# A change to a kernel

A Trainium2 kernel in raw Bass. Each change is traced through the code before it is run; then its result is given, and at the end why.

## The inputs

From the reference program:

~~~python
D_MODEL = 1024
BATCH = 1
SEQ = 256
DEPTH = 1
DEC_BATCH = 8
DEC_SEQ = 1
PAST_LEN = 2048
PAGE_SIZE = 128
N_META = 16
RET_HEADS = 4
RET_DK = 128
RET_DV = 256
RET_QK = RET_HEADS * RET_DK
RET_V = RET_HEADS * RET_DV
CHUNK = 128
LEAD_PAD = (-N_META) % CHUNK
ROPE_BASE = 10000.0
POOL_WINDOWS = (2, 4, 8, 16)
POOL_GROUPS = 4
POOL_GROUP_DIM = D_MODEL // 8
POOL_WIDTH = POOL_GROUPS * POOL_GROUP_DIM
POOL_BUF = max(POOL_WINDOWS) - 1
N_EXPERTS = 32
TOP_K = 4
D_FF = D_MODEL
SWIGLU_LIMIT = 7.0
SWIGLU_ALPHA = 1.702
MOE_BLOCK = 128
EPS = 1e-6
IN_WIDTHS = (RET_QK, RET_QK, RET_V, RET_V, POOL_WIDTH, D_MODEL, D_MODEL)
IN_TOTAL = sum(IN_WIDTHS)
IN_SPLITS = tuple(int(s) for s in np.cumsum(IN_WIDTHS)[:-1])
kernel_name = "gated_retention_pool_moe_step"
_drawn_inputs = setup_inputs
def setup_inputs(seed: int = 0) -> dict:
    key = jax.random.key(seed)
    ks = jax.random.split(key, 24)
    f32 = jnp.float32
    nrm = lambda k, shape, s: jax.random.normal(k, shape, f32) * s
    return {
        "x_prompt": nrm(ks[0], (BATCH, SEQ, D_MODEL), 1.0),
        "x_sample": nrm(ks[1], (DEC_BATCH, DEC_SEQ, D_MODEL), 1.0),
        "state_ret": nrm(ks[2], (DEPTH, DEC_BATCH, RET_HEADS, RET_DK, RET_DV), 0.5),
        "state_pool": nrm(ks[3], (DEPTH, DEC_BATCH, POOL_BUF, POOL_WIDTH), 1.0),
        "meta_tokens": nrm(ks[4], (N_META, D_MODEL), 1.0),
        "norm_mix": 1.0 + nrm(ks[5], (DEPTH, D_MODEL), 0.05),
        "w_in": nrm(ks[6], (DEPTH, D_MODEL, IN_TOTAL), D_MODEL ** -0.5),
        "ret_gn": 1.0 + nrm(ks[7], (DEPTH, RET_V), 0.05),
        "pool_w": nrm(ks[8], (DEPTH, POOL_GROUPS, POOL_GROUP_DIM, POOL_GROUP_DIM), POOL_GROUP_DIM ** -0.5),
        "pool_scale": 1.0 + nrm(ks[9], (DEPTH, POOL_WIDTH), 0.05),
        "w_ret_branch": nrm(ks[10], (DEPTH, RET_V, D_MODEL), RET_V ** -0.5),
        "w_pool_branch": nrm(ks[11], (DEPTH, POOL_WIDTH, D_MODEL), POOL_WIDTH ** -0.5),
        "w_out": nrm(ks[12], (DEPTH, D_MODEL, D_MODEL), D_MODEL ** -0.5),
        "norm_ffn": 1.0 + nrm(ks[13], (DEPTH, D_MODEL), 0.05),
        "w_router": nrm(ks[14], (DEPTH, D_MODEL, N_EXPERTS), D_MODEL ** -0.5),
        "b_router": nrm(ks[15], (DEPTH, N_EXPERTS), 0.01),
        "w_gate_up": nrm(ks[16], (DEPTH, N_EXPERTS, D_MODEL, 2 * D_FF), D_MODEL ** -0.5),
        "b_gate_up": nrm(ks[17], (DEPTH, N_EXPERTS, 2 * D_FF), 0.02),
        "w_down": nrm(ks[18], (DEPTH, N_EXPERTS, D_FF, D_MODEL), D_FF ** -0.5),
        "b_down": nrm(ks[19], (DEPTH, N_EXPERTS, D_MODEL), 0.02),
        "norm_final": 1.0 + nrm(ks[20], (D_MODEL,), 0.05),
    }
def setup_inputs(seed=0):
    import zlib
    import numpy as np
    out = dict(_drawn_inputs(seed))
    spreads = {}
    factors = {'b_gate_up': 5.648, 'b_down': 6.54}
    for name, (base, spread) in spreads.items():
        noise = np.random.default_rng([zlib.crc32(name.encode()), seed]).standard_normal(out[name].shape)
        drawn = base * np.exp(spread * noise) if base else spread * noise
        out[name] = __import__('jax').numpy.asarray(drawn.astype(out[name].dtype))
    for name, factor in factors.items():
        out[name] = (out[name] * factor).astype(out[name].dtype)
    return out
~~~

## The kernel

This version passes the check below. Parts that the changes do not touch are left out, as marked.

~~~python
from contextlib import ExitStack
import numpy as np
import concourse.bass as bass
from concourse import mybir
F32 = mybir.dt.float32
F32R = mybir.dt.float32r
I32 = mybir.dt.int32
U32 = mybir.dt.uint32
ALU = mybir.AluOpType
ACT = mybir.ActivationFunctionType
AX = mybir.AxisListType
P = 128
D = 1024
KD = D // P
NPR, NS, NM = 256, 8, 16
NT = NPR + NS
NA = NT + NM
H, DK, DV = 4, 128, 256
PG = 4
WINDOWS = (2, 4, 8, 16)
PBUF = 15
NE = 32
TOPK = 4
CAP = 64
NPASS = -(-NT // CAP)
NPAIR = NE // 2
# ... lines 27 to 32 left out
RING = 8
RING_EARLY = 6
KC = KD // 2
HEAD = [(0, "gu", k) for k in range(KC)] + [(1, "gu", k) for k in range(KC)]
DOWN = [(0, "dn", q) for q in range(KC)]
BODY = [(0, "gu", k) for k in range(KC)] + DOWN + [(1, "gu", k) for k in range(KC)]
# ... lines 39 to 44 stand in the diff
PROJ = [*range(8, 16), *range(4, 8), *range(0, 4), *range(24, 28), *range(16, 24), *range(28, 36), *range(36, 44)]
N_IN = len(PROJ)
T_POOL, T_YB, T_YA, T_OUT, T_END = 44, 48, 56, 64, 72
AUX_BANKS = {}
# ... lines 49 to 74 left out
    last = 0
# ... lines 76 to 82 left out
C_PB = N_IN // 2
C_RET, C_OUT = C_PB + 2, C_PB + 6
def last_tile(i):
    kind, c = CHUNKS[i]
    return {"in": c + 1, "pb": T_YB + 4 * c + 3, "ret": T_YA + 2 * c + 1, "out": T_OUT + 2 * c + 1}[kind]
# ... lines 88 to 94 stand in the diff
    _o += _w
N_CONST = _o + (-_o) % 4
EARLY = CONST["before"][0]
N_KEPT = CONST["cos"][0]
def constants():
    c = np.zeros((P, N_CONST), np.float32)
    def put(name, v):
        o, w = CONST[name]
        c[:, o:o + w] = v
# ... lines 104 to 121 left out
    meta, of_row = np.zeros((P, 1), np.float32), np.zeros((P, NS), np.float32)
    for h in range(H):
        meta[32 * h + NS:32 * h + NS + NM, 0] = np.exp((NM - 1 - np.arange(NM, dtype=np.float32)) * g[h])
# ... lines 125 to 130 stand in the diff
    return np.log1p(-np.exp2(np.float32(-5.0) - np.arange(H, dtype=np.float32))).astype(np.float32)
CHUNK_DEC = [float(np.exp(np.float32(P) * g)) for g in log_decay()]
STEP_DEC = [float(np.exp(g)) for g in log_decay()]
def build(nc, ins, outs):
# ... lines 135 to 137 left out
    with ExitStack() as ctx:
        def sem(name):
            return ctx.enter_context(nc.semaphore(name))
# ... lines 141 to 143 left out
        def msb(name, n):
            return sb(name, n, F32, mixer_only)
        ring = sb("ring", RING_EARLY * SLOT)
        def slot(s):
            if s < RING_EARLY:
                return ring[:, s * SLOT:(s + 1) * SLOT]
            return late_ring[:, (s - RING_EARLY) * SLOT:(s - RING_EARLY + 1) * SLOT]
# ... lines 151 to 160 left out
        rope_x = in_ring(2 * NA).rearrange("p (s t) -> p s t", s=2)
        rope_y = in_ring(2 * NA).rearrange("p (s t) -> p s t", s=2)
# ... lines 163 to 168 left out
        consts = sb("consts", N_KEPT)
        def const(name):
            o, w = CONST[name]
            return consts[:, o:o + w] if o < N_KEPT else mix_consts[:, o - N_KEPT:o - N_KEPT + w]
        ident, ones = const("ident"), const("ones")
        z_T = sb("z_T", KD * NT).rearrange("p (k t) -> p k t", k=KD)
        y_T = z_T
# ... lines 176 to 191 left out
        ffn_pairs = small[:, 128:136]
# ... lines 193 to 197 left out
        place = sb("place", 3 * (NE + 2)).rearrange("p (t e) -> p t e", t=3)
# ... lines 199 to 225 left out
        qd_all = msb("qd", 2 * H * P)
        qd = qd_all.rearrange("p (c h i) -> p c h i", c=2, h=H)
        match = qd_all[:, 0:3 * TOPK * NE].rearrange("p (t j e) -> p t j e", t=3, j=TOPK)
# ... lines 229 to 234 stand in the diff
        mixer_only.close()
        late_ring = sb("late_ring", (RING - RING_EARLY) * SLOT)
        x_T = sb("x_T", KD * P).rearrange("p (k j c) -> p k j c", k=KD, j=2)
        act_T = sb("act_T", 2 * KD * CAP).rearrange("p (j k c) -> p j k c", j=2, k=KD)
# ... lines 239 to 241 left out
        one_hot, pair_hot, gated = (sb(n, 3 * P).rearrange("p (t j c) -> p t j c", t=3, j=2)
# ... lines 243 to 247 left out
        hot_T, hot_last = (sb(n, NT, F32R) for n in ("hot_T", "hot_last"))
        slot_gates = sb("slot_gates", 4)
        slot_gate, slot_gate_last = (slot_gates[:, i:i + 1] for i in range(2))
# ... lines 251 to 253 left out
        act_last = out_sq.rearrange("p (j k c) -> p j k c", j=2, k=KD)
        psum = ctx.enter_context(nc.psum_tensor("psum", [P, 8, 512], F32))
# ... lines 256 to 259 left out
        Y_HALVES = [(n, t) for n in range(2) for t in (0, 1, 2)]
# ... lines 261 to 266 left out
        expert_in = [sem(f"expert_in{s}") for s in range(RING)]
# ... lines 268 to 270 left out
        params_turned, params_ready, x_turned, u_ready, kept = (
            sem(n) for n in ("params_turned", "params_ready", "x_turned", "u_ready", "kept"))
        tile_done, act_took, dve_took = sem("tile_done"), sem("act_took"), sem("dve_took")
        aux_done, aux_took, roped = sem("aux_done"), sem("aux_took"), sem("roped")
        pooled_ready, k_only_ready, k_meta_ready, few_cleared = (
            sem(n) for n in ("pooled_ready", "k_only_ready", "k_meta_ready", "few_cleared"))
        outer_read, o_s_ready, ret_out = sem("outer_read"), sem("o_s_ready"), sem("ret_out")
        spread_ready, spread_rooted = sem("spread_ready"), sem("spread_rooted")
        zeroed = sem("zeroed")
# ... lines 280 to 285 stand in the diff
        dve_step, act_step, pool_step = sem("dve_step"), sem("act_step"), sem("pool_step")
        used, half_done = sem("used"), sem("half_done")
        one_hot_ready, pair_hot_ready, gated_ready, gathered, x_ready = (
            sem(n) for n in ("one_hot_ready", "pair_hot_ready", "gated_ready", "gathered", "x_ready"))
        raw_ready, hidden_turned, hidden_took, silu_ready, act_ready = (
            sem(n) for n in ("raw_ready", "hidden_turned", "hidden_took", "silu_ready", "act_ready"))
        gate_biased, gate_clipped, up_clipped = sem("gate_biased"), sem("gate_clipped"), sem("up_clipped")
        down_half, out_ready, out_split, hot_ready = (sem(n) for n in ("down_half", "out_ready", "out_split", "hot_ready"))
        gates_turned, g_T_ready, g_b_ready, scattered, y_added = (
# ... lines 295 to 301 stand in the diff
            sem(n) for n in ("y_full", "y_sq", "y_summed", "y_weighted", "y_rms", "y_rstd", "y_ready", "y_s_ready"))
        class Steps:
# ... lines 304 to 316 left out
        TILES = ((0, P), (P, P), (2 * P, NS))
        gu_w = ins["w_gate_up"].rearrange("l e (k p i) f -> (l e) p k (i f)", p=P, i=2)
        dn_w = ins["w_down"].rearrange("l e (k p i) f -> (l e) p k (i f)", p=P, i=4)
        def chunk_slot(chunks, c, b=0):
            return (c if chunks is HEAD else len(HEAD) + b * len(BODY) + c) % RING
        def chunk_number(r, chunks, p, c):
            if chunks is HEAD:
                return PASS * r + c
            return PASS * r + len(BODY) * (p - 1) + len(HEAD) + c
        def chunk_there(r, chunks, p, c, b=0):
            before = c if chunks is HEAD else len(HEAD) + b * len(BODY) + c
# ... lines 328 to 331 left out
        def load_chunk(sp, chunks, p, c, b=0):
            j, part, k = chunks[c]
            s = chunk_slot(chunks, c, b)
            if part == "gu":
                e = 2 * (0 if chunks is HEAD else p) + j
                src = gu_w[bass.ds(e, 1), :, k, :].rearrange("a p f -> p (a f)")
# ... lines 338 to 352 stand in the diff
            w_in = ins["w_in"].rearrange("l (k p) n -> p (l k) n", p=P)
            w_pb = ins["w_pool_branch"].rearrange("l (k p) n -> p (l k) n", p=P)
            w_ret = ins["w_ret_branch"].rearrange("l (k p) n -> p (l k) n", p=P)
            w_out = ins["w_out"].rearrange("l (k p) n -> p (l k) n", p=P)
            for t in range(2):
                sp.dma_start(tok[:, t, :], x_prompt[0, t * P:(t + 1) * P, :]).then_inc(x_in[t], 16)
            sp.wait_ge(cleared, 2)
            sp.dma_start(tok[0:NS, 2, :], x_sample.rearrange("b s d -> (b s) d")).then_inc(x_in[2], 16)
# ... lines 361 to 393 left out
            sp.wait_ge(dve_took, T_OUT - T_YB)
            for s in range(RING_EARLY, RING):
                load_chunk(sp, HEAD, None, s)
            for s in range(2):
                sp.wait_ge(tile_done, last_tile(len(CHUNKS) - MIX_SLOTS + 2 * s + 1) + 1)
# ... lines 399 to 405 stand in the diff
            with sp.Fori(1, NPAIR - 1, 2) as p:
                for b in range(2):
                    stream(0, BODY, p + b, b)
            sp.wait_ge(passes_ready, 1)
            passes = sp.value_load(passes_i[0:1, 0:1], min_val=1, max_val=NPASS)
# ... lines 411 to 507 left out
        def _(pe):
# ... lines 509 to 583 left out
            def read_state(b):
                pe.wait_ge(aux_took, AUX_AT[("outer", b)] + 1)
                for h in range(H):
# ... lines 587 to 600 stand in the diff
                              stop=final and t == 2)
# ... lines 602 to 611 left out
            pe.transpose(psum[:, 1, 0:28], rows[0:28, 0:P], ident[0:28, 0:28]).then_inc(params_turned, 1)
# ... lines 613 to 617 left out
            for n in range(T_END):
                if n >= 3:
# ... lines 620 to 626 stand in the diff
                elif n < T_YB:
                    width, nk = NT, 1
# ... lines 629 to 632 left out
                    mm(o[:, 0:NT], pool_w[:, g], pooled[:, g], start=True, stop=True).then_inc(tile_done, 1)
                    continue
                elif n < T_YA:
                    d = n - T_YB
                    i, cols, x, width, nk = C_PB + d // 4, (d % 4) * P, pooled, NT, PG
# ... lines 638 to 640 left out
                else:
                    d = n - (T_YA if n < T_OUT else T_OUT)
                    i = (C_RET if n < T_OUT else C_OUT) + d // 2
                    cols, width, nk = (d % 2) * P, NT, KD
# ... lines 645 to 648 left out
                    if n == T_OUT:
                        pe.wait_ge(dve_took, T_OUT - T_YB)
# ... lines 651 to 656 left out
                for k in range(nk):
# ... lines 658 to 675 stand in the diff
                for d in range(KD):
                    last = pe.transpose(banks((4, 6, 0)[t], 2)[0:n, d * P:(d + 1) * P], y_T[:, d, c0:c0 + n], ident)
# ... lines 678 to 683 left out
            before = const("before")
# ... lines 685 to 693 left out
            def use_gate_up(r, chunks, p, c, j, half, b=0):
                k = chunks[c][2]
                e = 2 * p + j
# ... lines 697 to 703 stand in the diff
                for i, n in order[2 * half:2 * half + 2]:
                    x = x_T[:, 2 * k + i, 1 - j]
                    gate, up = (slot(s)[:, i * UNIT + a + n * 512:i * UNIT + a + (n + 1) * 512] for a in (0, D))
                    first, final = k == 0 and i == 0, k == KC - 1 and i == 1
# ... lines 708 to 713 left out
            def down_rows(slots, hidden, h, i, n):
                for j in range(2):
                    w = slot(slots[j])[:, i * D + n * 512:i * D + (n + 1) * 512]
                    last = mm(psum[j * CAP:(j + 1) * CAP, 4 + n], hidden[:, j, 4 * h + i], w, start=h == 0 and i == 0,
                              stop=h == 1 and i == 3)
                if h == 1 and i == 3 and n == 0:
                    last.then_inc(down_half, 1)
                return last
            def down_there(r, chunks, p, c, b=0):
                slots = [chunk_slot(chunks, c + j, b) for j in range(2)]
                for j in range(2):
                    pe.wait_ge(expert_in[slots[j]], chunk_there(r, chunks, p, c + j, b))
                return slots
            def use_down(r, chunks, p, c, b=0):
                slots = down_there(r, chunks, p, c, b)
                h = chunks[c][2] // 2
                order = [(i, n) for n in range(2) for i in range(4)] if h else [(i, n) for i in range(4)
                                                                              for n in range(2)]
# ... lines 732 to 753 stand in the diff
                        pe.wait_ge(raw_ready, 2 * NE * r + 4 * p + 2 * j + 1 + m // 4)
                    f0 = m // 4 * 4 * P + m % 4
                    last = pe.transpose(psum[:, 6 + m // 4, (m % 4) * P:(m % 4 + 1) * P],
                                        h_raw[:, j, f0:f0 - m % 4 + 4 * P:4], ident)
                last.then_inc(hidden_turned, 1)
            def gather(r, g, half, bank):
                if half == 0:
                    pe.wait_ge(one_hot_ready, GATHERS * r + g + 1)
                for k in range(4 * half, 4 * half + 4):
                    d0 = k // 2 * 2 * P + k % 2
                    for t in range(3):
                        last = mm(psum[:, bank + half, (k % 4) * P:(k % 4 + 1) * P],
                                  normed[:, t, d0:d0 - k % 2 + 2 * P:2],
                                  one_hot[:, t].rearrange("p j c -> p (j c)"), start=t == 0, stop=t == 2)
                last.then_inc(gathered, 1)
# ... lines 769 to 773 left out
            def turn_gated(r, p, bank):
                pe.wait_ge(gated_ready, NPAIR * r + p + 1)
                for t in range(3):
                    last = pe.transpose(psum[:, bank, t * P:(t + 1) * P], gated[:, t].rearrange("p j c -> p (j c)"), ident)
                last.then_inc(gated_turned, 1)
# ... lines 779 to 793 left out
            def top_up(n, t, hot, final):
                c0, rows_n = TILES[t]
                o, c = y_tok(t)[0:rows_n, n * 512:(n + 1) * 512], slice(n * 512, (n + 1) * 512)
                mm(o, hot[:, c0:c0 + rows_n], out_hi[:, c], start=False, stop=False)
                return mm(o, hot[:, c0:c0 + rows_n], out_lo[:, c], start=False, stop=final)
# ... lines 799 to 809 left out
            def one_pass(r, known=None):
# ... lines 811 to 865 stand in the diff
                    for half in range(2):
                        use_gate_up(r, LAST, p, c, 0, half)
                    if 1 <= c < 3:
                        gather(r, p + 1, c - 1, 2)
                    if c == 0:
                        pe.wait_ge(y_added, ADDS * r + KD * p + 1)
                        turn_hidden(r, p - 1, 1)
                pe.wait_ge(x_ready, 2 * GATHERS * r + 2 * GATHERS)
                for c in range(KC, 2 * KC):
                    for half in range(2):
                        use_gate_up(r, LAST, p, c, 1, half)
                    if c == KC:
                        pe.wait_ge(hidden_took, NE * r + 2 * p)
                        turn_hidden(r, p, 0)
                        turn_gated(r, p - 1, 4)
                    if c == KC + 2:
                        turn_gated(r, p, 5)
# ... lines 883 to 902 stand in the diff
                with pe.Fori(0, NPASS - 1) as past:
                    r = past + 1
                    with pe.If(passes > r):
                        pe.wait_ge(out_split, 2 * NPAIR * r + 1)
                        for n, t in Y_HALVES:
                            last = top_up(n, t, hot_last, True)
                        last.then_inc(y_whole, 1)
# ... lines 910 to 917 left out
        def _(act_e):
# ... lines 919 to 934 left out
            for n in range(T_YB):
                act_e.wait_ge(tile_done, n + 1)
                ps = psum[:, n % 3]
                if n < K0:
                    if n >= 2:
                        act_e.wait_ge(aux_done, AUX_AT[("v", n - 2)] + 1)
                    last = nc.scalar.copy(v_T[:, n % 2], ps[:, 0:NA])
                elif n < P0:
# ... lines 943 to 951 stand in the diff
                    nc.scalar.copy(p_s[:, g], ps[:, NPR:NT])
                    last = nc.scalar.copy(p_ext[:, g, NM:], ps[:, 0:NPR])
# ... lines 954 to 967 left out
                if n in ROOT_AFTER:
                    i = ROOT_AFTER[n]
                    heads = 1 if i == 2 else H
                    act_e.wait_ge(spread_ready, i + 1)
# ... lines 972 to 977 stand in the diff
            act_e.wait_ge(rstd_ready, 2)
            for t, (_, n) in enumerate(TILES):
                act_e.wait_ge(y_turned, t + 1)
                A(normed[0:n, t], banks((4, 6, 0)[t], 2)[0:n], ACT.Copy, scale=rstd[0:n, t:t + 1]).then_inc(xn_ready, 1)
            def exponents():
                act_e.wait_ge(neg_ready, 1)
                for t, (_, n) in enumerate(TILES):
                    A(expd[0:n, t], logits[0:n, t], ACT.Exp, bias=neg_top[0:n, t:t + 1]).then_inc(exp_ready, 1)
# ... lines 986 to 997 left out
            def take_down(r, p, last, gate):
                act_e.wait_ge(down_half, NPAIR * r + p + 1)
                act_e.wait_ge(g_T_ready, NPAIR * r + p + 1)
                A(out_hi[:, 0:512], psum[:, 4], ACT.Copy, scale=gate).then_inc(out_ready, 1)
                act_e.wait_ge(used, last + 1)
                A(out_hi[:, 512:D], psum[:, 5], ACT.Copy, scale=gate).then_inc(out_ready, 1)
# ... lines 1004 to 1060 left out
        def _(dve):
# ... lines 1062 to 1146 left out
            for k in range(KD):
                dve.wait_ge(kept, k + 1)
                V.scalar_tensor_tensor(u_T[:, k], x_kept[:, k], norm_mix[:, k:k + 1], rstd_row, ALU.mult,
                                       ALU.mult).then_inc(u_ready, 1)
            for n in range(T_OUT):
                if K0 <= n < P0:
                    j = n - K0
                    dve.wait_ge(act_took, n + 1)
# ... lines 1155 to 1163 stand in the diff
                    else:
                        h = j - H
# ... lines 1166 to 1225 left out
            step.wait()
            V.tensor_reduce(chosen[:, :, :], match.rearrange("p t j e -> p t e j"), AX.X, ALU.add).then_inc(
# ... lines 1228 to 1234 stand in the diff
                                 psum[:, 2, 0:3 * NE].rearrange("p (t e) -> p t e", t=3), ALU.add))
            step.wait()
            iota = const("iota").rearrange("p (t j c) -> p t j c", t=1, j=1).broadcast_to([P, 3, 2, CAP])
            def same_place(out, c0):
# ... lines 1239 to 1246 stand in the diff
                    dve.wait_ge(gathered, 2 * GATHERS * r + 2 * g + 1 + half)
                    V.tensor_tensor(x_T[:, k].rearrange("p k j c -> p k (j c)"),
# ... lines 1249 to 1275 stand in the diff
            step(V.tensor_scalar(beyond, const("passes")[0:1], most, None, ALU.is_lt))
            step.wait()
# ... lines 1278 to 1290 left out
            V.tensor_tensor(gates[:, :, :], gates[:, :, :],
                            gate_rec.rearrange("p (t a) -> p t a", a=1).broadcast_to([P, 3, NE]),
                            ALU.mult).then_inc(gates_ready, 1)
# ... lines 1294 to 1299 stand in the diff
            def choose(r, g):
                dve.wait_ge(gathered, 2 * GATHERS * r + 2 * g)
                same_place(one_hot, 2 * g).then_inc(one_hot_ready, 1)
            def take_down(r, p, gate):
                for n in range(2):
                    c = slice(n * 512, (n + 1) * 512)
                    dve.wait_ge(out_ready, 2 * NPAIR * r + 2 * p + 1 + n)
                    V.scalar_tensor_tensor(out_lo[:, c], psum[:, 4 + n], gate, out_hi[:, c].bitcast(F32), ALU.mult,
                                           ALU.subtract).then_inc(out_split, 1)
            def take_hot(r, p, hot):
                dve.wait_ge(g_T_ready, NPAIR * r + p + 1)
                V.tensor_scalar(hot[:, :], g_T[:, :], 0.0, None, ALU.is_gt).then_inc(hot_ready, 1)
            def gate_pair(r, p):
                same_place(pair_hot, 2 * p + 1).then_inc(pair_hot_ready, 1)
                dve.wait_ge(pair_hot_ready, NPAIR * r + p + 1)
                V.tensor_tensor(gated, pair_hot, gates_s[:, :, bass.ds(2 * p, 2)].rearrange(
                    "p t (j c) -> p t j c", c=1).broadcast_to([P, 3, 2, CAP]), ALU.mult).then_inc(gated_ready, 1)
# ... lines 1317 to 1326 left out
            def after_silu(r, p, j, hidden):
                n = NE * r + 2 * p + j
                dve.wait_ge(up_clipped, n + 1)
                dve.wait_ge(silu_ready, n + 1)
                V.scalar_tensor_tensor(hidden[:, j], hu, 1.0, hs, ALU.add, ALU.mult).then_inc(act_ready, 1)
            def add_scattered(r, n):
                for d in range(KD):
                    dve.wait_ge(scattered, ADDS * r + KD * n + d + 1)
                    V.tensor_tensor(y_T[:, d], y_T[:, d], psum[:, 6 + d % 2, 0:NT], ALU.add).then_inc(y_added, 1)
            def load_passes():
                dve.wait_ge(passes_ready, 1)
                return dve.value_load(passes_i[0:1, 0:1], min_val=1, max_val=NPASS)
# ... lines 1339 to 1363 stand in the diff
                take_last_x(r)
                before_silu(r, p, 0)
                after_silu(r, p, 0, act_last)
                take_hot(r, p - 1, hot_T)
                dve.wait_ge(gated_turned, NPAIR * r + p)
# ... lines 1369 to 1375 left out
            passes = one_pass(0)
            with dve.If(passes > 1):
                with dve.Fori(0, NPASS - 1) as past:
                    r = past + 1
                    with dve.If(passes > r):
# ... lines 1381 to 1392 stand in the diff
                c = slice(n * 512, (n + 1) * 512)
                if t < 2:
                    dve.wait_ge(y_sq, i + 1)
                    V.tensor_tensor(normed[:, t, c], y_tok(t)[:, c], w_final[:, c], ALU.mult).then_inc(y_weighted, 1)
# ... lines 1397 to 1423 left out
~~~

## The check

Each version is built for the chip and then run in the instruction-level simulator with its race detector on. The run must end, and the outputs must be finite and agree with the reference within bounds. A version can fail by a data race, a semaphore race, a deadlock, NaN or inf, wrong values, a read of memory that it has not written, or a refusal by the build. The simulator fills memory that was never written with NaN and refuses most reads of bytes that still belong to an earlier tile.

## Change 1, to the kernel above

~~~diff
--- before.py
+++ after.py
@@ -39,6 +39,7 @@
 LAST = HEAD + DOWN + [(1, "dn", q) for q in range(KC)]
 PASS = len(HEAD) + (NPAIR - 2) * len(BODY) + len(LAST)
 assert PASS % RING == 0 and 2 * len(BODY) % RING == 0 and NPAIR % 2 == 0
+BIAS_AT = 9
 ADDS = KD * (NPAIR - 1)
 GATHERS = NPAIR + 1
 V0, K0, Q0, P0, G0, GA0, GB0 = 0, 8, 12, 16, 20, 28, 36
@@ -88,7 +89,7 @@
 ROOT_AFTER = {21: 0, 23: 1, 34: 2}
 CONST = {}
 _o = 0
-for _n, _w in (("ident", 128), ("eps", 4), ("before", 128), ("ones", 128), ("iota", CAP), ("experts", NE), ("passes", 8),
+for _n, _w in (("ident", 128), ("eps", 4), ("before", 128), ("ones", 128), ("iota", CAP), ("experts", NE), ("passes", 8), ("fold", NE),
                ("cos", NA), ("sin", NA), ("mask", H * P), ("q_dec", H * P), ("k_dec", H), ("meta_dec", 1),
                ("of_row", NS)):
     CONST[_n] = (_o, _w)
@@ -125,6 +126,7 @@
         of_row[32 * h:32 * h + NS] = np.eye(NS)
     put("meta_dec", meta)
     put("of_row", of_row)
+    put("fold", np.tile(np.eye(NE), (P // NE, 1)))
     put("eps", EPS)
     return c
 def log_decay():
@@ -229,6 +231,7 @@
         pool_w = msb("pool_w", PG * P).rearrange("p (g e) -> p g e", g=PG)
         w_router = msb("w_router", KD * NE).rearrange("p (k e) -> p k e", k=KD)
         b_router = msb("b_router", NE)
+        logit_parts = msb("logit_parts", NT)
         squares = qk[:, D:2 * D]
         squares_last, squares_sum = (sc[:, a:a + 3 * P] for a in (0, 3 * P))
         both_squares = sc[:, 0:6 * P]
@@ -280,6 +283,7 @@
         y_squared, y_turned, xn_ready, router_ready, totals_done = (
             sem(n) for n in ("y_squared", "y_turned", "xn_ready", "router_ready", "totals_done"))
         squares_summed = sem("squares_summed")
+        parts_done, parts_took = sem("parts_done"), sem("parts_took")
         logits_done, neg_ready, exp_ready, chosen_ready, placed, passes_ready, place_ready = (
             sem(n) for n in ("logits_done", "neg_ready", "exp_ready", "chosen_ready", "placed", "passes_ready",
                              "place_ready"))
@@ -295,7 +299,9 @@
             sem(n) for n in ("gates_turned", "g_T_ready", "g_b_ready", "scattered", "y_added"))
         gated_turned = sem("gated_turned")
         y_first_ready = sem("y_first_ready")
-        bias_in, last_in = sem("bias_in"), [sem(f"last_in{i}") for i in range(2)]
+        bias_in, last_in = sem("bias_in"), sem("last_in")
+        later_in = [sem(f"later_in{i}") for i in range(4)]
+        x_second_ready, zeros_ready = sem("x_second_ready"), sem("zeros_ready")
         y_whole, y_kept, y_returned, y_restored = (sem(n) for n in ("y_whole", "y_kept", "y_returned", "y_restored"))
         ffn_in, b_gu_in, gates_ready = (sem(n) for n in ("ffn_in", "b_gu_in", "gates_ready"))
         y_full, y_sq, y_summed, y_weighted, y_rms, y_rstd, y_ready, y_s_ready = (
@@ -338,15 +344,17 @@
                 sp.dma_start(slot(s), src).then_inc(expert_in[s], 16)
                 return
             e, h = 2 * (p - 1 + j) + k % 2, k // 2
-            if chunks is not LAST or c < len(LAST) - 2:
+            if chunks is not LAST:
                 src = dn_w[bass.ds(e, 1), :, h, :].rearrange("a p f -> p (a f)")
                 sp.dma_start(slot(s), src).then_inc(expert_in[s], 16)
                 return
-            for i, n in ((0, 2), (2, 1), (3, 1)):
+            final = c == len(LAST) - 1
+            for i, n in ((0, 2), (2, 1), (3, 1)) if final else ((0, 2), (2, 2)):
                 for x in range(2):
                     to = chunk_slot(chunks, c - 1 + x, b)
                     src = dn_w[bass.ds(e - 1 + x, 1), :, h, i * D:(i + n) * D].rearrange("a p f -> p (a f)")
-                    sp.dma_start(slot(to)[:, i * D:(i + n) * D], src).then_inc(last_in[i - 2] if i else expert_in[to], 16)
+                    sp.dma_start(slot(to)[:, i * D:(i + n) * D], src).then_inc(
+                        last_in if i == 3 else later_in[2 * j + h] if i else expert_in[to], 16)
         block = ctx.enter_context(nc.Block())
         @block.sync
         def _(sp):
@@ -399,7 +407,7 @@
                 load_chunk(sp, HEAD, None, 4 + s)
             def stream(r, chunks, p, b=0):
                 for c in range(len(chunks)):
-                    if chunks is LAST and c == len(LAST) - 2:
+                    if chunks is LAST and chunks[c][1] == "dn" and chunks[c][2] % 2 == 0:
                         continue
                     sp.wait_ge(used, chunk_number(r, chunks, p, c) - RING + 1)
                     load_chunk(sp, chunks, p, c, b)
@@ -587,14 +595,26 @@
                     last = mm(psum[32 * h:32 * h + 32, 3, 0:DV], q_only[:, h, b], state_s[:, b % 4, h], start=b == 0,
                               stop=b == NS - 1)
                 last.then_inc(outer_read, 1)
-            def add_logits(d):
+            def add_parts(blocks):
+                pe.wait_ge(dve_took, T_OUT + blocks[-1] - T_YB + 1)
+                for d in blocks:
+                    g = d % 4
+                    last = mm(psum[NE * g:NE * (g + 1), 7, 0:NT], w_router[:, d], y_T[:, d], start=d < 4,
+                              stop=d >= 3)
+                return last
+            def fold_parts():
+                pe.wait_ge(parts_took, 1)
+                for t in (0, 2, 1):
+                    c0, n = TILES[t]
+                    mm(psum[0:n, 3, t * NE:(t + 1) * NE], logit_parts[:, c0:c0 + n], const("fold"), start=t == 0, stop=False)
+            def add_last_logits():
+                d = KD - 1
                 pe.wait_ge(dve_took, T_OUT + d - T_YB + 1)
                 for t in (0, 2, 1):
                     c0, n = TILES[t]
-                    last = mm(psum[0:n, 3, t * NE:(t + 1) * NE], y_T[:, d, c0:c0 + n], w_router[:, d],
-                              start=d == 0 and t == 0, stop=False)
-                if d == KD - 1:
-                    last.then_inc(logits_done, 1)
+                    last = mm(psum[0:n, 3, t * NE:(t + 1) * NE], y_T[:, d, c0:c0 + n], w_router[:, d], start=False,
+                              stop=False)
+                last.then_inc(logits_done, 1)
             def add_squares(of, final):
                 for t in range(3):
                     last = mm(psum[:, 3, 3 * NE + t:3 * NE + t + 1], of[:, t * P:(t + 1) * P], ones[:, 0:1], start=False,
@@ -620,7 +640,7 @@
                     wait_taken(pe, n - 3)
                 o = psum[:, n % 3]
                 if n < N_IN:
-                    i, width = n // 2, (NA if n < G0 else NT)
+                    i, width = n // 2, (NA if n < Q0 or P0 <= n < G0 else NT)
                     w = unit(8 + i % MIX_SLOTS).rearrange("p (k n) -> p k n", k=KD)
                     cols = (n % 2) * P
                     x, nk = u_T, KD
@@ -658,18 +678,20 @@
                     if n == 0:
                         pe.wait_ge(u_ready, k + 1)
                     last = mm(o[:, 0:width], w[:, k, cols:cols + P], x[:, k, 0:width], start=k == 0, stop=k == nk - 1)
-                    if n > T_OUT and k == nk // 2 - 1:
-                        if n == T_OUT + 1:
-                            pe.wait_ge(router_ready, 1)
-                        add_logits(n - T_OUT - 1)
+                    if n == T_OUT + 4 and k == nk // 2 - 1:
+                        pe.wait_ge(router_ready, 1)
+                        add_parts((0, 1, 2, 3))
+                    if n == T_OUT + 7 and k == nk // 2 - 1:
+                        add_parts((4, 5, 6)).then_inc(parts_done, 1)
                 last.then_inc(tile_done, 1)
                 for a in AUX_AFTER[n]:
                     aux(a)
                 if 25 <= n < 25 + NS:
                     read_state(n - 25)
+            fold_parts()
             pe.wait_ge(y_squared, KD - 1)
             add_squares(squares_sum, False)
-            add_logits(KD - 1)
+            add_last_logits()
             pe.wait_ge(y_squared, KD)
             add_squares(squares_last, True).then_inc(squares_summed, 1)
             for t, (c0, n) in enumerate(TILES):
@@ -697,7 +719,10 @@
                 s = chunk_slot(chunks, c, b)
                 if half == 0:
                     if k % 2 == 0:
-                        pe.wait_ge(x_ready, 2 * GATHERS * r + e + 1 + j + k // 2)
+                        if chunks is HEAD and j == 1:
+                            pe.wait_ge(x_second_ready, 2 * r + 1 + k // 2)
+                        else:
+                            pe.wait_ge(x_ready, 2 * GATHERS * r + e + 1 + j + k // 2)
                     pe.wait_ge(expert_in[s], chunk_there(r, chunks, p, c, b))
                 order = [(i, n) for n in range(2) for i in range(2)] if k == KC - 1 else [(i, n) for i in range(2)
                                                                                           for n in range(2)]
@@ -732,22 +757,32 @@
                 for i, n in order:
                     last = down_rows(slots, act_T, h, i, n)
                 last.then_inc(used, 2)
-            def use_last_down(r, c):
+            def use_last_down(r, c, hidden, piece):
                 p = NPAIR - 1
-                h = LAST[c][2] // 2
-                slots = down_there(r, LAST, p, c)
-                if h == 0:
+                j, _, k = LAST[c]
+                h = k // 2
+                if piece == 0:
+                    slots = down_there(r, LAST, p, c)
+                else:
+                    slots = [chunk_slot(LAST, c + x) for x in range(2)]
+                    pe.wait_ge(later_in[2 * j + h], 32 * r + 32)
+                if j == 1 and h == 0 and piece == 0:
                     for n in range(2):
                         pe.wait_ge(out_split, 2 * NPAIR * r + 2 * p + n)
-                        for i in range(4):
-                            last = down_rows(slots, act_last, h, i, n)
+                        for i in range(2):
+                            last = down_rows(slots, hidden, h, i, n)
                 else:
-                    for i in range(4):
-                        if i >= 2:
-                            pe.wait_ge(last_in[i - 2], 32 * r + 32)
+                    for i in (2 * piece, 2 * piece + 1):
+                        if j == 1 and h == 1 and i == 3:
+                            hold_clock(r)
+                            pe.wait_ge(last_in, 32 * r + 32)
                         for n in range(2):
-                            last = down_rows(slots, act_last, h, i, n)
-                last.then_inc(used, 2)
+                            last = down_rows(slots, hidden, h, i, n)
+                if piece == 1:
+                    last.then_inc(used, 2)
+            def hold_clock(r):
+                pe.wait_ge(zeros_ready, r + 1)
+                mm(psum[:, 0], one_hot[:, 0].rearrange("p j c -> p (j c)"), consts[:, 0:512], start=False, stop=False)
             def turn_hidden(r, p, j):
                 for m in range(KD):
                     if m % 4 == 0:
@@ -811,55 +846,59 @@
                 if known is None:
                     pe.wait_ge(xn_ready, 3)
                 gather(r, 0, 0, 4)
-                gather(r, 0, 1, 4)
                 if known is None:
                     count_tokens()
                 for c in range(KC):
                     for half in range(2):
                         use_gate_up(r, HEAD, 0, c, 0, half)
+                    if c == 1:
+                        gather(r, 0, 1, 4)
                     if c == 2:
                         turn_gates(r)
                 pe.wait_ge(y_added, ADDS * r + 1)
                 turn_hidden(r, 0, 0)
-                gather(r, 1, 0, 0)
-                gather(r, 1, 1, 0)
                 pe.wait_ge(g_b_ready, r + 1)
                 for c in range(KC, 2 * KC):
-                    if c == KC + 1:
-                        pe.wait_ge(bias_in, 16)
-                        pe.wait_ge(hidden_took, NE * r + 1)
                     for half in range(2):
+                        if c == 2 * KC - 1 and half == 1:
+                            pe.wait_ge(hidden_took, NE * r + 1)
+                            pe.wait_ge(x_ready, 2 * GATHERS * r + 4)
                         use_gate_up(r, HEAD, 0, c, 1, half)
-                        if KC + 1 <= c < KC + 3:
-                            d = 4 * (c - KC - 1) + 2 * half
-                            scatter(r, 0, (d, d + 1), bias=True)
-                with pe.Fori(1, NPAIR - 1, 2) as odd:
-                    for b in range(2):
-                        p = odd + b
-                        for c in range(KC):
-                            for half in range(2):
-                                use_gate_up(r, BODY, p, c, 0, half, b)
-                                if c == 2:
-                                    gather(r, p + 1, half, 2)
-                            if c == 0:
-                                pe.wait_ge(y_added, ADDS * r + KD * p + 1)
-                                turn_hidden(r, p - 1, 1)
-                        pe.wait_ge(act_ready, NE * r + 2 * p)
-                        use_down(r, BODY, p, KC, b)
-                        turn_hidden(r, p, 0)
-                        turn_gated(r, p - 1, 0)
-                        use_down(r, BODY, p, KC + 2, b)
-                        pe.wait_ge(x_ready, 2 * GATHERS * r + 2 * p + 4)
-                        for c in range(2 * KC, 3 * KC):
-                            if c == 2 * KC + 1:
-                                pe.wait_ge(hot_ready, NPAIR * r + p)
-                                pe.wait_ge(out_split, 2 * NPAIR * r + 2 * p + 1)
-                                pe.wait_ge(hidden_took, NE * r + 2 * p + 1)
-                            for half in range(2):
-                                use_gate_up(r, BODY, p, c, 1, half, b)
-                                if 2 * KC + 1 <= c < 2 * KC + 3:
-                                    d = 4 * (c - 2 * KC - 1) + 2 * half
-                                    scatter(r, p, (d, d + 1))
+                    if KC + 1 <= c < KC + 3:
+                        gather(r, 1, c - KC - 1, 0)
+                def bodies(first, end, added):
+                    with pe.Fori(first, end, 2) as odd:
+                        for b in range(2):
+                            p = odd + b
+                            for c in range(KC):
+                                for half in range(2):
+                                    use_gate_up(r, BODY, p, c, 0, half, b)
+                                    if c == 2:
+                                        gather(r, p + 1, half, 2)
+                                if c == 0:
+                                    pe.wait_ge(y_added, ADDS * r + KD * (p - 1 + added) + 1)
+                                    turn_hidden(r, p - 1, 1)
+                            pe.wait_ge(act_ready, NE * r + 2 * p)
+                            use_down(r, BODY, p, KC, b)
+                            turn_hidden(r, p, 0)
+                            turn_gated(r, p - 1, 0)
+                            use_down(r, BODY, p, KC + 2, b)
+                            pe.wait_ge(x_ready, 2 * GATHERS * r + 2 * p + 4)
+                            for c in range(2 * KC, 3 * KC):
+                                if c == 2 * KC + 1:
+                                    pe.wait_ge(hot_ready, NPAIR * r + p)
+                                    pe.wait_ge(out_split, 2 * NPAIR * r + 2 * p + 1)
+                                    pe.wait_ge(hidden_took, NE * r + 2 * p + 1)
+                                for half in range(2):
+                                    use_gate_up(r, BODY, p, c, 1, half, b)
+                                    if 2 * KC + 1 <= c < 2 * KC + 3:
+                                        d = 4 * (c - 2 * KC - 1) + 2 * half
+                                        scatter(r, p - 1 + added, (d, d + 1))
+                bodies(1, BIAS_AT, 0)
+                pe.wait_ge(bias_in, 16)
+                pe.wait_ge(y_added, ADDS * r + KD * (BIAS_AT - 1) + 1)
+                scatter(r, BIAS_AT - 1, range(KD), bias=True)
+                bodies(BIAS_AT, NPAIR - 1, 1)
                 passes = load_passes() if known is None else known
                 p = NPAIR - 1
                 for c in range(KC):
@@ -883,20 +922,27 @@
                         turn_y(0)
                 pe.wait_ge(act_ready, NE * r + 2 * p)
                 pe.wait_ge(g_T_ready, NPAIR * r + NPAIR)
-                use_down(r, LAST, p, 2 * KC)
+                use_last_down(r, 2 * KC, act_T, 0)
                 pe.wait_ge(hidden_took, NE * r + 2 * p + 1)
                 turn_hidden(r, p, 1)
+                use_last_down(r, 2 * KC, act_T, 1)
                 turn_y(1)
-                use_down(r, LAST, p, 2 * KC + 2)
+                use_last_down(r, 2 * KC + 2, act_T, 0)
+                use_last_down(r, 2 * KC + 2, act_T, 1)
                 pe.wait_ge(hidden_took, NE * r + NE)
                 turn_y(2)
                 pe.wait_ge(act_ready, NE * r + NE)
-                use_last_down(r, 3 * KC)
+                use_last_down(r, 3 * KC, act_last, 0)
                 pe.wait_ge(hot_ready, NPAIR * r + NPAIR - 1)
-                for n, t in Y_HALVES:
-                    top_up(n, t, hot_T, False)
+                for t in range(3):
+                    top_up(0, t, hot_T, False)
+                use_last_down(r, 3 * KC, act_last, 1)
+                for t in range(3):
+                    top_up(1, t, hot_T, False)
                 pe.wait_ge(hot_ready, NPAIR * r + NPAIR)
-                use_last_down(r, 3 * KC + 2)
+                use_last_down(r, 3 * KC + 2, act_last, 0)
+                use_last_down(r, 3 * KC + 2, act_last, 1)
+                hold_clock(r)
                 return passes
             passes = one_pass(0)
             with pe.If(passes > 1):
@@ -943,9 +989,10 @@
                     j = n - K0
                     if j >= 2:
                         act_e.wait_ge(roped, j - 1)
-                    nc.scalar.copy(rope_y[0:64, j % 2], ps[64:128, 0:NA])
-                    nc.scalar.copy(rope_y[64:128, j % 2], ps[0:64, 0:NA])
-                    last = nc.scalar.copy(rope_x[:, j % 2], ps[:, 0:NA])
+                    w = NA if n < Q0 else NT
+                    nc.scalar.copy(rope_y[0:64, j % 2, 0:w], ps[64:128, 0:w])
+                    nc.scalar.copy(rope_y[64:128, j % 2, 0:w], ps[0:64, 0:w])
+                    last = nc.scalar.copy(rope_x[:, j % 2, 0:w], ps[:, 0:w])
                 elif n < G0:
                     g = n - P0
                     nc.scalar.copy(p_ext[:, g, 0:NM], ps[:, NT:NA])
@@ -972,6 +1019,8 @@
                     A(spread[:, 0:heads], moments[:, 0:heads, 1], ACT.Sqrt, bias=const("eps")[:, 0:1]).then_inc(
                         spread_rooted, 1)
             A(small[:, 1:2], small[:, 0:1], ACT.Sqrt)
+            act_e.wait_ge(parts_done, 1)
+            nc.scalar.copy(logit_parts[:, :], psum[:, 7, 0:NT]).then_inc(parts_took, 1)
             act_e.wait_ge(squares_summed, 1)
             A(rms, psum[:, 3, 3 * NE:3 * NE + 3], ACT.Sqrt, bias=const("eps")[:, 0:1], scale=1.0 / D).then_inc(rms_done, 1)
             act_e.wait_ge(zeroed, 6)
@@ -1155,9 +1204,10 @@
                     if j == 0:
                         dve.wait_ge(consts_in, 32)
                     s = DK ** -0.5 if j < H else 1.0
-                    x, y = rope_x[:, j % 2], rope_y[:, j % 2]
-                    step(V.scalar_tensor_tensor(x, x, s, const("cos"), ALU.mult, ALU.mult))
-                    step(V.scalar_tensor_tensor(y, y, s, const("sin"), ALU.mult, ALU.mult))
+                    w = NA if j < H else NT
+                    x, y = rope_x[:, j % 2, 0:w], rope_y[:, j % 2, 0:w]
+                    step(V.scalar_tensor_tensor(x, x, s, const("cos")[:, 0:w], ALU.mult, ALU.mult))
+                    step(V.scalar_tensor_tensor(y, y, s, const("sin")[:, 0:w], ALU.mult, ALU.mult))
                     step.wait()
                     if j < H:
                         V.tensor_tensor(k_T[:, j], x, y, ALU.add).then_inc(roped, 1)
@@ -1228,7 +1278,6 @@
                 chosen_ready, 1)
             dve.wait_ge(chosen_ready, 1)
             step(V.tensor_scalar(place[:, :, 1:NE + 1], chosen[:, :, :], -FAR, FAR, ALU.mult, ALU.add))
-            V.memset(one_hot[:, :, 0], 0.0).then_inc(zeroed, 1)
             step.wait()
             dve.wait_ge(placed, 1)
             step(V.tensor_tensor(place[:, :, 1:NE + 1], place[:, :, 1:NE + 1],
@@ -1239,8 +1288,7 @@
                 return V.tensor_tensor(out, iota, place[:, :, bass.ds(c0, 2)].rearrange(
                     "p t (j c) -> p t j c", c=1).broadcast_to([P, 3, 2, CAP]), ALU.is_equal)
             def choose_first():
-                V.tensor_tensor(one_hot[:, :, 1], iota[:, :, 0], place[:, :, 1:2].broadcast_to([P, 3, CAP]),
-                                ALU.is_equal).then_inc(one_hot_ready, 1)
+                same_place(one_hot, 1).then_inc(one_hot_ready, 1)
             def take_x(r, g, bank):
                 for half in range(2):
                     k = slice(4 * half, 4 * half + 4)
@@ -1249,27 +1297,30 @@
                                     psum[:, bank + half].rearrange("p (k c) -> p k c", k=4),
                                     ffn_pairs[:, k].rearrange("p (k c) -> p k c", c=1).broadcast_to([P, 4, P]),
                                     ALU.mult).then_inc(x_ready, 1)
+            def take_one_x(half, bank, j, to):
+                k = slice(4 * half, 4 * half + 4)
+                return V.tensor_tensor(x_T[:, k, to], psum[:, bank + half].rearrange("p (k j c) -> p k j c", k=4, j=2)[:, :, j],
+                                       ffn_pairs[:, k].rearrange("p (k c) -> p k c", c=1).broadcast_to([P, 4, CAP]),
+                                       ALU.mult)
             def take_last_x(r):
                 for half in range(2):
-                    k = slice(4 * half, 4 * half + 4)
                     dve.wait_ge(gathered, 2 * GATHERS * r + 2 * NPAIR + 1 + half)
-                    V.tensor_tensor(x_T[:, k, 0], psum[:, 2 + half].rearrange("p (k j c) -> p k j c", k=4, j=2)[:, :, 0],
-                                    ffn_pairs[:, k].rearrange("p (k c) -> p k c", c=1).broadcast_to([P, 4, CAP]),
-                                    ALU.mult).then_inc(x_ready, 1)
-            def take_first_x(r):
+                    take_one_x(half, 2, 0, 0).then_inc(x_ready, 1)
+                V.memset(one_hot[:, :, :, :], 0.0).then_inc(zeros_ready, 1)
+            def take_first_x(r, half):
+                dve.wait_ge(gathered, 2 * GATHERS * r + 1 + half)
+                take_one_x(half, 4, 0, 1).then_inc(x_ready, 1)
+                take_one_x(half, 4, 1, 0).then_inc(x_second_ready, 1)
+            def take_second_x(r):
                 for half in range(2):
-                    k = slice(4 * half, 4 * half + 4)
-                    dve.wait_ge(gathered, 2 * GATHERS * r + 1 + half)
-                    V.tensor_tensor(x_T[:, k, 1], psum[:, 4 + half].rearrange("p (k j c) -> p k j c", k=4, j=2)[:, :, 1],
-                                    ffn_pairs[:, k].rearrange("p (k c) -> p k c", c=1).broadcast_to([P, 4, CAP]),
-                                    ALU.mult).then_inc(x_ready, 1)
-            dve.wait_ge(zeroed, 7)
+                    dve.wait_ge(gathered, 2 * GATHERS * r + 3 + half)
+                    take_one_x(half, 0, 1, 1).then_inc(x_ready, 1)
             choose_first()
             for t, (_, n) in enumerate(TILES):
                 last = V.tensor_scalar(neg_top[0:n, t:t + 1], top[0:n, t, 0:1], -1.0, None, ALU.mult)
             last.then_inc(neg_ready, 1)
             dve.wait_ge(ffn_in, 16)
-            take_first_x(0)
+            take_first_x(0, 0)
             dve.wait_ge(totals_done, 1)
             step(V.tensor_reduce(most, psum[0:1, 3, 0:NE], AX.X, ALU.max))
             step.wait()
@@ -1294,6 +1345,7 @@
             dve.wait_ge(gates_ready, 1)
             V.tensor_scalar(gates_s[:, :, :], gates[:, :, :], 1.0 / ALPHA, None, ALU.mult).then_inc(y_added, 1)
             dve.wait_ge(y_added, 1)
+            take_first_x(0, 1)
             def bias(e, m0):
                 return b_gu[:, bass.ds(e, 1), m0:m0 + KD].rearrange("p a (m c) -> p (a m) c", c=1).broadcast_to(
                     [P, KD, CAP])
@@ -1339,25 +1391,29 @@
             def one_pass(r, known=None):
                 choose(r, 1)
                 before_silu(r, 0, 0)
-                take_x(r, 1, 0)
+                take_second_x(r)
                 after_silu(r, 0, 0, act_T)
-                add_scattered(r, 0)
                 dve.wait_ge(gates_turned, r + 1)
                 V.memset(gates[:, :, :], 0.0).then_inc(gates_ready, 1)
+                dve.wait_ge(act_ready, NE * r + 1)
                 before_silu(r, 0, 1)
                 after_silu(r, 0, 1, act_T)
-                with dve.Fori(1, NPAIR - 1) as p:
-                    choose(r, p + 1)
-                    gate_pair(r, p - 1)
-                    before_silu(r, p, 0)
-                    take_x(r, p + 1, 2)
-                    dve.wait_ge(used, chunk_number(r, BODY, p, 2 * KC - 1) + 1)
-                    after_silu(r, p, 0, act_T)
-                    take_hot(r, p - 1, hot_T)
-                    take_down(r, p - 1, slot_gate)
-                    add_scattered(r, p)
-                    before_silu(r, p, 1)
-                    after_silu(r, p, 1, act_T)
+                def bodies(first, end, added):
+                    with dve.Fori(first, end) as p:
+                        choose(r, p + 1)
+                        gate_pair(r, p - 1)
+                        before_silu(r, p, 0)
+                        take_x(r, p + 1, 2)
+                        dve.wait_ge(used, chunk_number(r, BODY, p, 2 * KC - 1) + 1)
+                        after_silu(r, p, 0, act_T)
+                        take_hot(r, p - 1, hot_T)
+                        take_down(r, p - 1, slot_gate)
+                        add_scattered(r, p - 1 + added)
+                        before_silu(r, p, 1)
+                        after_silu(r, p, 1, act_T)
+                bodies(1, BIAS_AT, 0)
+                add_scattered(r, BIAS_AT - 1)
+                bodies(BIAS_AT, NPAIR - 1, 1)
                 p = NPAIR - 1
                 choose(r, p + 1)
                 gate_pair(r, p - 1)
@@ -1381,12 +1437,13 @@
                         V.tensor_scalar(place[:, :, :], place[:, :, :], float(CAP), None, ALU.subtract).then_inc(
                             place_ready, 1)
                         dve.wait_ge(place_ready, r)
-                        dve.wait_ge(gathered, 2 * GATHERS * r)
+                        dve.wait_ge(y_whole, r)
                         choose_first()
                         for d in range(KD):
                             dve.wait_ge(y_returned, KD * past + d + 1)
                             V.tensor_copy(y_T[:, d], psum[:, 4 + d % 2, 0:NT]).then_inc(y_restored, 1)
-                        take_first_x(r)
+                        for half in range(2):
+                            take_first_x(r, half)
                         one_pass(r, passes)
             dve.wait_ge(final_in, 16)
             for i, (n, t) in enumerate(Y_HALVES):
~~~

### Trace

1. Hunks in order.
   - `BIAS_AT = 9` is added. `CONST` gains `fold`, 32 columns, before `cos`.
   - `logit_parts` (NT columns) is added, with semaphores `parts_done`, `parts_took`, `later_in`, `x_second_ready` and `zeros_ready`. `last_in` becomes a single semaphore.
   - `load_chunk` splits all LAST down pairs; `stream` skips every even down chunk of LAST.
   - Logits are summed in bank 7 in four 32-row groups, copied by ACT, then folded into bank 3.
   - The Q projections use width NT.
   - HEAD's second expert takes x from the first gather, through `x_second_ready`.
   - `use_last_down` works in pieces; `hold_clock` writes bank 0.
   - PE's body loop becomes `bodies(first, end, added)`, with the bias scatter between two calls.
   - ACT and DVE follow: rope widths, `choose_first`, `take_one_x`, `take_second_x`, DVE `bodies`, and a `y_whole` wait.

2. `fold` and `hold_clock`. N_KEPT was 128+4+128+128+64+32+8 = 492 and is now 524. `consts[:, 0:512]` is therefore inside the tile. `fold` is `np.tile(np.eye(32), (4, 1))`, 128 by 32, so the matmul with `logit_parts` sums the four row groups.

3. `add_parts`. For d = 0..3, `start=d < 4` clears bits in quadrants 0..3 of bank 7, one quadrant each. The Trainium skill's PSUM page says a first matmul clears the bank times only the quadrants it writes, so the four groups do not disturb one another. d = 4, 5, 6 add to quadrants 0, 1, 2. d = 7 goes straight to bank 3 after the fold. In bank 3, `start=t == 0` comes first over all 128 rows; t = 2 and t = 1 then use disjoint columns. Later transposes use banks 6 and 7, behind PE's own `parts_took` wait. This part holds.

4. First gather. `same_place(one_hot, 1)` takes place columns 1 and 2, experts 0 and 1. `take_one_x(half, 4, 0, 1)` puts expert 0 in x slot 1, and `(…, 1, 0)` puts expert 1 in slot 0. `use_gate_up` reads slot `1 - j`, which agrees. The second gather uses columns 2 and 3, and `take_second_x` copies j = 1, expert 2, into slot 1, which pair 1 reads first. `x_ready` then counts 2 for the first gather and 4 after the second; pair 1 asks for 3 and 4. PE issues the second gather after all slot 1 reads of HEAD j = 0, so the overwrite is ordered by `gathered`. The bank of `turn_gates` is left out, so its distance from the late read of bank 5 cannot be judged.

5. Zeros for `hold_clock`. The memset of `one_hot` follows `gathered` at 2·GATHERS·r + 34, the full 2·17, so no gather still reads it. `choose_first` of a later pass waits for `y_whole`, which PE increments after the last `hold_clock`. This is ordered.

6. Scatter count. PE runs `bodies(1, 9, 0)`: p = 1..8 with scatter numbers 0..7. The bias scatter is number 8. `bodies(9, 15, 1)` gives p = 9..14 and numbers 9..14. That is 15 scatters, matching ADDS = 8·15. DVE makes the same 15 `add_scattered` calls. The totals agree; the order between them still needs the loop run by hand.

7. The seam between p = 8 and p = 9 is the place to run by hand, with r = 0.
   DVE at p = 8: `add_scattered(r, 7)` brings `y_added` to 1 + 64 = 65. Next come `before_silu(r, 8, 1)` and `after_silu(r, 8, 1, act_T)`. Only after these does `add_scattered(r, BIAS_AT - 1)` stand.
   PE after p = 8: `pe.wait_ge(y_added, 65)` is met. `scatter(r, 8, range(KD), bias=True)` follows. Then p = 9, c = 0 issues its gate-up matmuls and `pe.wait_ge(y_added, ADDS * r + KD * (p - 1 + added) + 1)` = 8·9 + 1 = 73. After that wait comes `turn_hidden(r, p - 1, 1)`, which is `turn_hidden(0, 8, 1)`.

8. Question: can DVE reach `add_scattered(r, 8)` without `turn_hidden(0, 8, 1)`? `after_silu(r, 8, 1)` waits for `up_clipped` and `silu_ready` at n + 1 with n = 2·8 + 1 = 17, so 18 of each. These are the clipped halves and silu of the second expert of pair 8. Their input is the turned hidden block that `turn_hidden` writes to banks 6 and 7. For j = 1 of pair 8 that call exists only in the next body at c = 0. The body of `before_silu` is left out, but the value it makes is computed from that block. DVE therefore stands in `before_silu` or `after_silu` for (8, 1), with `y_added` at 65.

9. Question: does PE pass the 73 wait some other way? `y_added` is incremented in the printed lines by the single `gates_s` step and by `add_scattered`, one per d. At 65, eight more are needed, and they are exactly those of `add_scattered(r, 8)`. PE needs them before the turn, and DVE needs the turn before them. DVE is in-order, so it cannot skip ahead. PE's transposes sit behind its own wait; the reorder the Trainium skill's TensorE page allows is only of weight loads. The cycle holds whatever the left-out lines of `scatter` do. If `scatter` also waits for its two alternating banks 6 + d%2 to be taken, PE stops even earlier, at d = 2.

10. Comparison with the ordinary trip. At p = 5, PE scatters number 4 during j = 1 of p = 5, DVE adds it before `before_silu(5, 1)`, and p = 6 waits for 8·5 + 1 = 41, already reachable. In the old HEAD, `add_scattered(r, 0)` stood before `before_silu(r, 0, 1)`. Only the new seam puts an add after the silu that depends on the turn gated by that add.

11. Remaining places, briefly. The LAST down loads: an even chunk is skipped, and the odd one loads both slots after `used`, with the later pieces counted 32 each on `later_in` and `last_in`; the numbers agree with 32r + 32. The rope widths of 264 for Q match the shorter projection.

12. Weighing: the unseen bank of `turn_gates` is only possible trouble. The wait cycle at the seam is met in pass 0 on every schedule, since `Fori` reaches p = 9 regardless of data. The forecast is a hang, with PE waiting for `y_added` and DVE waiting for the hidden block of pair 8's second expert.

Verdict before the run: it deadlocks (chance of passing: 4 in 100).

### Result

The version deadlocked.

~~~text
DeadlockException: Deadlock detected!
simulate(): machine quiescent with 30 timeline(s) still parked — deadlock:
  Core 0: PE waits for DVE, DVE waits for PE.
  The program has branches, so an instruction said to be still to come may never run.
  Core 0: PE is stuck at I-2517 (Matmult, kernel.py:820): y_added (Sem199) is 65 and must be >= 66. DVE I-5958 (TensorTensor, kernel.py:1387) adds 1 on each pass of its loop, and DVE is stuck in that loop at I-6941; 47 more instructions would add to it.
  Core 0: DVE is stuck at I-6941 (FusedRegOps, just before kernel.py:1373): hidden_turned (Sem184) is 17 and must be >= 18. PE I-2573 (Matmult, kernel.py:791) woul
~~~

## Trying a fix

Step 9 found this cycle, at the early stop its last sentence allows. PE needs `y_added` 66 for d = 2 of the bias scatter and has 65; DVE needs `hidden_turned` 18, from `turn_hidden(0, 8, 1)`, and has 17. DVE's ninth add must precede `before_silu(r, 8, 1)`.

~~~diff
--- before.py
+++ after.py
@@ -1399,20 +1399,22 @@
                 before_silu(r, 0, 1)
                 after_silu(r, 0, 1, act_T)
-                def bodies(first, end, added):
-                    with dve.Fori(first, end) as p:
-                        choose(r, p + 1)
-                        gate_pair(r, p - 1)
-                        before_silu(r, p, 0)
-                        take_x(r, p + 1, 2)
-                        dve.wait_ge(used, chunk_number(r, BODY, p, 2 * KC - 1) + 1)
-                        after_silu(r, p, 0, act_T)
-                        take_hot(r, p - 1, hot_T)
-                        take_down(r, p - 1, slot_gate)
-                        add_scattered(r, p - 1 + added)
-                        before_silu(r, p, 1)
-                        after_silu(r, p, 1, act_T)
-                bodies(1, BIAS_AT, 0)
-                add_scattered(r, BIAS_AT - 1)
-                bodies(BIAS_AT, NPAIR - 1, 1)
+                def body(p, added, adds=1):
+                    choose(r, p + 1)
+                    gate_pair(r, p - 1)
+                    before_silu(r, p, 0)
+                    take_x(r, p + 1, 2)
+                    dve.wait_ge(used, chunk_number(r, BODY, p, 2 * KC - 1) + 1)
+                    after_silu(r, p, 0, act_T)
+                    take_hot(r, p - 1, hot_T)
+                    take_down(r, p - 1, slot_gate)
+                    for n in range(adds):
+                        add_scattered(r, p - 1 + added + n)
+                    before_silu(r, p, 1)
+                    after_silu(r, p, 1, act_T)
+                with dve.Fori(1, BIAS_AT - 1) as p:
+                    body(p, 0)
+                body(BIAS_AT - 1, 0, 2)
+                with dve.Fori(BIAS_AT, NPAIR - 1) as p:
+                    body(p, 1)
                 p = NPAIR - 1
                 choose(r, p + 1)
~~~

With pair 8 taken out of the loop, DVE adds scatters 7 and 8 in a row, `y_added` reaches 73, and PE can turn the second hidden block of pair 8. All totals stay. The bias scatter needs nothing from that block in the printed lines. The risks are left-out ACT lines and a fault later in the pass, in the split LAST loads, `hold_clock` or the final top-up, which the hang kept from running. Chance of passing: 80 in 100.

The patched version passed the check.

The pass confirms that moving the bias add ahead of `before_silu(r, 8, 1)` ends the hang; the faults feared later in the pass did not show in the simulator (the patched version was not run on a chip). That y_added 66 belongs to d = 2 rests on a left-out line of `scatter`. The patch cures the cycle with PE's program and all totals kept. In DVE's program pair 8's body now stands outside the loops.

## Why change 1 failed

The rule comes from the code: two in-order streams, each waiting for an increment that stands behind the other's wait. Before the change the bias add stood ahead of `before_silu(r, 0, 1)`, as each pair's add stands in the loop body. A chip would hang too (not run); the Trainium skill's hang guide lists unsatisfiable semaphore waits as a cause.

The trace in hindsight. The forecast was right. Steps 8 and 9 decided it.

Step 7 is false in "Then p = 9, c = 0 issues its gate-up matmuls": PE stopped before that, inside the bias scatter. Step 9 allowed for this with "PE stops even earlier, at d = 2", on a left-out line that the message bears out. Step 12 repeats the slip in "since `Fori` reaches p = 9": neither engine gets to p = 9, and the cycle closes before it.

Step 8 left `before_silu` or `after_silu` open; the message's `hidden_turned` wait points to `before_silu`. The bank of `turn_gates` in step 4 stays unknown from the print, though the patched version, with the same PE code, passed in the simulator.

To carry over. When an extra scatter-and-add step is inserted between two loops on both engines, run the seam by hand and check that neither engine's add or turn stands behind a wait that the other can meet only afterwards; matching totals do not show this.
